# A change to a kernel

A Trainium2 kernel in raw Bass. Each change is traced through the code before it is run; then its result is given, and at the end why.

## The inputs

From the reference program:

~~~python
D_MODEL = 1024
BATCH = 1
SEQ = 256
DEPTH = 2
GRID_W = 64
CTX_LEN = 256
N_EVEN = (DEPTH + 1) // 2
N_ODD = DEPTH // 2
HEAD_DIM = 64
BLK = 128
A_HEADS = 4
A_DIM = 128
A_WIDTH = A_HEADS * A_DIM
A_CHUNK = 64
B_HEADS = 8
B_KV = 2
B_WIN = 128
C_HEADS = 8
C_KV = 2
D_HEADS = 8
NA_ROWS = 8
NA_COLS = 16
MIX_WIDTH = A_WIDTH + B_HEADS * HEAD_DIM
D_FF = 2816
ROPE_THETA = 10000.0
EPS = 1e-6
NEG = -1e30
EVEN_SPLITS = (A_WIDTH, A_WIDTH, A_WIDTH, A_WIDTH, 4 * A_HEADS, B_HEADS * HEAD_DIM, B_KV * HEAD_DIM, B_KV * HEAD_DIM)
ODD_SPLITS = (C_HEADS * HEAD_DIM, C_KV * HEAD_DIM, C_KV * HEAD_DIM, D_HEADS * HEAD_DIM, D_HEADS * HEAD_DIM, D_HEADS * HEAD_DIM)
EVEN_COLS = sum(EVEN_SPLITS)
ODD_COLS = sum(ODD_SPLITS)
f32 = jnp.float32
PLE_DIM = 256
BLOCK = 128
N_MIXERS = 3
LN_EPS = 1e-5
DEEPNORM_ALPHA = (2 * DEPTH) ** 0.25
DEEPNORM_BETA = (8 * DEPTH) ** -0.25
A_GROUPS = ((128, 1), (512, 4), (2048, 16))
A_HEADS_2 = D_MODEL // HEAD_DIM
B_KV_HEADS = 2
C_N_SEL = 16
def setup_inputs(seed=0):
    out = dict(first_inputs(seed))
    for name, value in second_inputs(seed + 1).items():
        if name != "x":
            out[name + "_2"] = value
    return out
def setup_inputs(seed=0):
    import zlib
    import numpy as np
    out = dict(_drawn_inputs(seed))
    spreads = {}
    factors = {'ada_b': 2.951,
     'norm_g': 8.0,
     'ffn_conv_b': 8.0,
     'mlstm_head_g': 8.0,
     'swa_qk_g': 8.0,
     'swa_sink': 8.0,
     'gqa_qk_g': 8.0,
     'na_qk_g': 8.0,
     'na_rpb': 8.0,
     'b_sinks_2': 8.0}
    for name, (base, spread) in spreads.items():
        noise = np.random.default_rng([zlib.crc32(name.encode()), seed]).standard_normal(out[name].shape)
        drawn = base * np.exp(spread * noise) if base else spread * noise
        out[name] = jnp.asarray(drawn.astype(out[name].dtype))
    for name, factor in factors.items():
        out[name] = (out[name] * factor).astype(out[name].dtype)
    return out
~~~

## The kernel

This version passes the check below. Parts that the changes do not touch are left out, as marked.

~~~python
import concourse.bass as bass
from concourse import mybir
D = 1024
KD = D // 128
SEQ = 256
CTX = 256
TOK = CTX + SEQ
LAT = slice(CTX, TOK)
HD = 64
AH, AD = 4, 128
FF = 2816
FB = FF // 128
DFT = FB // 2
GROUPS = ((128, 1), (512, 4), (2048, 16))
NG = len(GROUPS)
# ... lines 16 to 29 left out
C_TRI, C_SEL, C_END = 2176, 2432, 2944
V_C, V_ADAB, V_NG, V_CONV = 0, 16, 112, 144
V_GB, V_HG, V_SWA, V_GQA, V_NA = 496, 500, 504, 506, 508
V_SINK, V_BSINK, V_LNG, V_LNB, V_END = 510, 518, 534, 550, 566
MK_BAND, MK_A, MK_B, MK_NA, MK_END = 0, 1024, 2176, 2560, 3072
class Mark:
    def __init__(self, eng, n, loop):
        self.eng, self.n, self.loop = eng, n, loop
    def value(self):
        if self.loop is None:
            return self.n
        if self.loop.open:
            return self.loop.i * self.loop.per[self.eng.name] + self.n
        return self.n + (self.loop.trips - 1) * self.loop.per[self.eng.name]
class Engine:
    def __init__(self, ctl, name, eng, sem, step=1):
        self.ctl, self.name, self.eng, self.sem, self.step = ctl, name, eng, sem, step
        self.n, self.seen = 0, {}
    def wait(self, *marks):
        need = {}
        for m in marks:
            for x in (m if isinstance(m, (list, tuple)) else [m]):
                if x is not None:
                    need.setdefault(x.eng.name, []).append(x)
        loop = self.ctl.loop
        for name in sorted(need):
            if loop is not None and name in loop.per:
                ms = [m for m in need[name] if m.loop is loop]
                if not ms:
                    continue
                top = max(ms, key=lambda m: m.n)
                key = top.n
            else:
                top = max(need[name], key=lambda m: m.value())
                key = top.value()
            if self.seen.get(name, -1) >= key:
                continue
            self.seen[name] = key
            self.eng.wait_ge(top.eng.sem, top.value())
    def count(self, ins):
        ins.then_inc(self.sem, self.step)
        self.n += self.step
        return Mark(self, self.n, self.ctl.loop if self.ctl.loop and self.name in self.ctl.loop.per else None)
    def __call__(self, op, *args, after=(), **kw):
        self.wait(*after)
        return self.count(op(*args, **kw))
class Moments(dict):
    def __missing__(self, name):
        return []
    def __setitem__(self, name, marks):
        super().__setitem__(name, list(marks) if isinstance(marks, (list, tuple)) else [marks])
# ... lines 81 to 86 left out
NAMES = ("pe", "dve", "act", "pool")
class Ctl:
    def __init__(self, nc, plan):
        self.nc, self.plan, self.at, self.loop, self.nloop = nc, plan, Moments(), None, 0
        self.engines = {}
    def engine(self, name, eng, step=1):
# ... lines 93 to 98 stand in the diff
        for e in es:
            e.wait(*marks)
# ... lines 101 to 112 stand in the diff
        base = {n: self.engines[n].n for n in NAMES}
        for n in NAMES:
            self.engines[n].seen = {}
        kinds = tuple({"pe": ET.PE, "dve": ET.DVE, "act": ET.Activation, "pool": ET.Pool}[n] for n in NAMES)
        with self.nc.Fori(0, trips, engines=kinds) as i:
            loop.i = i
            self.loop = loop
            for name, back in plan["keep"].items():
                self.at[name] = [Mark(self.engines[n], base[n] + off - loop.per[n], loop) for n, off in back]
            body(i)
            self.loop = None
        keep = {name: [(m.eng.name, m.n - base[m.eng.name]) for m in ms
                       if m.loop is loop and m.n > base[m.eng.name]] for name, ms in self.at.items()}
        self.plan[self.nloop] = {"per": {n: self.engines[n].n - base[n] for n in NAMES}, "keep": keep}
        loop.open = False
        for n in NAMES:
            e = self.engines[n]
            e.n = base[n] + trips * loop.per[n]
            e.seen = {}
        self.nloop += 1
class Ring:
    def __init__(self, ctl, sp, region):
        self.ctl, self.sp, self.region = ctl, sp, region
        self.sems = [ctl.nc.alloc_semaphore(f"w{s}") for s in range(PLACES)]
# ... lines 137 to 139 left out
class Stage:
# ... lines 141 to 144 left out
        self.marks = [None] * self.slots
    def place(self, s):
        return self.ring.region[:, s * self.width:(s + 1) * self.width]
    def take(self, s, engine):
        loop = self.ring.ctl.loop
        value = 16 * (self.ring.uses[s] + 1)
        engine.eng.wait_ge(self.ring.sems[s], value if loop is None else loop.i * 16 + value)
        return self.place(s).rearrange("p (k n) -> p k n", n=128)
    def used(self, s, mark):
        self.marks[s] = mark
    def stream(self):
        ring, sp = self.ring, self.ring.sp
        for s in range(self.slots):
            lo, hi = s * self.width, (s + 1) * self.width
            for n, a, b, m in ring.held:
                if n == s or (a < hi and b > lo):
                    v = m.value()
                    if v > ring.seen.get(m.eng.name, 0):
                        ring.seen[m.eng.name] = v
                        sp.wait_ge(m.eng.sem, v)
            arr, at = self.src[s]
            sp.dma_start(self.place(s), arr[at, :, :]).then_inc(ring.sems[s], 16)
        if self.trips > 1:
            with sp.Fori(0, self.trips - 1) as i:
                for s in range(self.slots):
                    m = self.marks[s]
                    sp.wait_ge(m.eng.sem, i * m.loop.per[m.eng.name] + m.n)
                    arr, at = self.src[s]
                    src = arr[bass.ds(i * self.step[s] + (self.step[s] + at), 1), :, :]
# ... lines 174 to 176 left out
        ring.held += [(s, s * self.width, (s + 1) * self.width, self.marks[s]) for s in range(self.slots)]
        for s in range(self.slots):
            ring.uses[s] += self.trips
def in_order(arr, slots, trips, tiles, ring, at=0):
    return Stage(ring, [(arr, at + s) for s in range(slots)], tiles, trips, [slots] * slots)
def build(nc, plan, d, out):
    ctl = Ctl(nc, plan)
    at = ctl.at
# ... lines 185 to 192 stand in the diff
    H = sb("h", KD * TOK)
    MIX = sb("mix", KD * TOK)
    BIG = sb("big", FB * TOK)
    SCR = sb("scratch", SCRATCH)
    region = sb("ring", RING)
    CT = sb("consts", C_END)
    VT = sb("vectors", V_END)
    CREP = sb("cond_rows", 2 * D)
    JUNK = sb("junk", D)
    MOD = sb("mod", 2 * 48 * 2)
    SM = sb("stats", 64)
    EPS = sb("eps", 2)
    ps = nc.alloc_psum_tensor("ps", [128, 8 * 512], F32)[:, :]
    BANK = [ps[:, 512 * b:512 * b + 512] for b in range(8)]
    def free(b):
        return f"bank {b} read"
    ring = Ring(ctl, sp, region)
    def v3(ap, n):
        return ap.rearrange("p (a n) -> p a n", n=n)
    arena = {"big": [BIG, 0, FB * TOK], "scr": [SCR, 0, SCRATCH]}
    def new_stage():
        ctl.fence()
        arena["big"][1] = arena["scr"][1] = 0
    def take(where, name, n):
        a = arena[where]
        assert a[1] + n <= a[2], (where, a[1], n)
        a[1] += n
# ... lines 220 to 257 stand in the diff
            PE.wait(at[free(b)])
            for k in range(KD):
                ins = te.matmul(BANK[b][0:2, 128 * (s % 4):128 * (s % 4) + 128], cs.ap[:, 2 * k:2 * k + 2],
                                w[:, k, :], start=k == 0, stop=k == KD - 1)
            m = PE.count(ins)
            st.used(s, m)
            if s % 4 == 3:
                at[free(b)] = A(sc.activation, rows2.ap[0:2, bass.ds(i * 1024 + 512 * b, 512)], BANK[b][0:2, :],
# ... lines 266 to 271 stand in the diff
    m = PE.count(ins)
    V(ve.tensor_tensor, v3(MOD[:, 0:2 * NF], 2), v3(BANK[2][:, 0:2 * NF], 2),
      VT[:, V_ADAB:V_ADAB + NF].rearrange("p (a b) -> p a b", b=1).broadcast_to([128, NF, 2]), ALU.add, after=[m])
    ADA = Area("mod sums", SM[:, 40:56])
    def ada_rest(st, slots, block, i, step):
        n = len(slots)
        for j, s in enumerate(slots):
            w = st.take(s, V).rearrange("p k n -> p (k n)")
            for c in range(2):
                m = V(ve.tensor_tensor_reduce, out=JUNK, in0=w, in1=CREP[:, c * D:c * D + D], scale=1.0,
                      scalar=0.0, op0=ALU.mult, op1=ALU.add, accum_out=ADA.ap[:, 2 * j + c:2 * j + c + 1],
                      after=[at["mod sums taken"], at["junk"]])
                at["junk"] = m
            st.used(s, m)
        bias = VT[:, bass.ds(i * step + (V_ADAB + block), n)]
        at["mod sums taken"] = V(ve.tensor_tensor, v3(MOD[:, bass.ds(i * (2 * step) + 2 * block, 2 * n)], 2),
                                 v3(ADA.ap[:, 0:2 * n], 2),
                                 bias.rearrange("p (a b) -> p a b", b=1).broadcast_to([128, n, 2]), ALU.add,
                                 after=[m])
# ... lines 291 to 293 left out
    def modulate(layer, half, lo, n, acc):
# ... lines 295 to 305 left out
        for k in range(KD):
            e, fn = (G, po.tensor_tensor) if k % 4 == 3 else (V, ve.tensor_tensor)
            mm = e(fn, hv[:, k, lo:lo + n], xv[:, k, lo:lo + n], rs.ap, ALU.mult, after=[m])
# ... lines 309 to 317 left out
    def product(st, s, rhs, b, n):
        w = st.take(s, PE)
        PE.wait(at[free(b)])
        for k in range(KD):
            ins = te.matmul(BANK[b][:, 0:n], w[:, k, :], rhs(k), start=k == 0, stop=k == KD - 1)
        m = PE.count(ins)
        st.used(s, m)
        return m
    def product_tokens(st, s, lhs, n, b):
        w = st.take(s, PE)
        PE.wait(at[free(b)])
        for t in range(n // 128):
            for k in range(KD):
                ins = te.matmul(BANK[b][:, 128 * t:128 * t + 128], lhs(k)[:, 128 * t:128 * t + 128], w[:, k, :],
                                start=k == 0, stop=k == KD - 1)
        m = PE.count(ins)
        st.used(s, m)
        return m
    def hk(lo, n):
        return lambda k: H[:, k * TOK + lo:k * TOK + lo + n]
# ... lines 338 to 342 left out
    def norm_finish(b, work, n, g, dst, sq):
        PE.wait(at[sq.name + " ready"], at[free(work)])
        m = PE.count(te.matmul(BANK[work][:, 0:n], blk, sq.ap[:, 0:n], start=True, stop=True))
        m = A(sc.activation, sq.ap[:, 0:n], BANK[work][:, 0:n], ACT.Ln, bias=EPS[:, 0:1], after=[m])
        at[free(work)] = m
# ... lines 348 to 350 left out
        at[free(b)] = m
        at[sq.name + " free"] = m
        at[dst.name + " ready"] = m
    def rotate(dst, lo, cos, sin, perm, work, tmp):
        y, n = dst.ap[:, lo:lo + SEQ], SEQ
        PE.wait(at[dst.name + " ready"], at[free(work)])
        mp = PE.count(te.matmul(BANK[work][:, 0:n], CT[:, perm:perm + 128], y, start=True, stop=True))
        mt = V(ve.tensor_tensor, tmp.ap[:, 0:n], BANK[work][:, 0:n], CT[:, sin:sin + n], ALU.mult,
               after=[mp, at[tmp.name + " free"]])
        at[free(work)] = mt
        mm = G(po.tensor_tensor, y, y, CT[:, cos:cos + n], ALU.mult, after=[mp, at[dst.name + " ready"]])
        md = G(po.tensor_tensor, y, y, tmp.ap[:, 0:n], ALU.add, after=[mm, mt])
        at[tmp.name + " free"] = md
        at[dst.name + " ready"] = md
    ROPE1 = (C_COS1, C_SIN1, C_PERM1)
    ROPE2 = (C_COS2, C_SIN2, C_PERM2)
    def scores(units, after):
        PE.wait(*after)
        for u in units:
            for q, k, b, c, n in u["qk"]:
                PE.wait(at[free(b)])
                ins = te.matmul(BANK[b][:, c:c + n], q, k, start=True, stop=True)
            m = PE.count(ins)
            for o in units:
                if o is u or "s" in o and o["banks"][0] == u["banks"][0]:
                    o["s"] = m
# ... lines 377 to 385 stand in the diff
                V(ve.memset, SM[:, 56:57], 0.0,
                  after=[u["s"], at[P.name + " free"], at[f"stats {j} free"], u.get("mask_ready"), at["cell"]])
                m = V(ve.tensor_tensor_reduce, out=P.ap[:, 0:n], in0=u["span"], in1=u["mask"], scale=1.0,
                      scalar=-3e38, op0=ALU.add, op1=ALU.max, accum_out=mx)
                at["cell"] = m
                for b in u["banks"]:
                    at[free(b)] = m
# ... lines 393 to 409 stand in the diff
            if u["mask"] is None:
                for b in u["banks"]:
                    at[free(b)] = me
# ... lines 413 to 426 stand in the diff
            for g0 in range(0, u["n"] // 128, 4):
                tb, pt = tbanks[turns[0] % len(tbanks)], PT[turns[0] % len(PT)]
                turns[0] += 1
                nk = min(4, u["n"] // 128 - g0)
                PE.wait(u["exp"][0], at[free(tb)])
# ... lines 432 to 439 left out
                else:
                    m = A(sc.activation, pt.ap[:, 0:128 * nk], BANK[tb][:, 0:128 * nk], ACT.Copy,
                          after=[m, at[pt.name + " free"]])
                at[free(tb)] = m
                u.setdefault("pt", []).append((pt, g0, nk, m))
        def times(u):
            PE.wait(at[free(ob)])
            last = u["n"] // 128 - 1
            for pt, g0, nk, m in u["pt"]:
                PE.wait(m)
                for c in range(nk):
                    ins = te.matmul(BANK[ob][:, HD * u["col"]:HD * u["col"] + HD],
# ... lines 452 to 456 left out
        for j in range(len(units) + 1):
            if j < len(units):
                turn(units[j])
            if extra:
# ... lines 461 to 473 stand in the diff
        PE.wait(at[O.name + " ready"], at[free(b)])
        for t in range(tiles):
            ins = te.transpose(BANK[b][:, 128 * t:128 * t + 128], O.ap[:, 128 * t:128 * t + 128], ident)
        m = PE.count(ins)
        at[O.name + " free"] = m
# ... lines 479 to 488 stand in the diff
        sq = [take("scr", f"square {e}", n) for e in range(2)]
        G(po.memset, acc.ap, 0.0)
        segs = [0, 1] if n == TOK else [1]
        def body(i):
            for e in range(4):
                PE.wait(at[free(e)])
# ... lines 495 to 502 left out
                marks = []
                for s in segs:
                    c0 = s * 256 if n == TOK else 0
                    gate = MOD[:, bass.ds(i * 8 + (layer * 96 + part * 16 + 2 * e + s), 1)]
                    xa = X[:, bass.ds(i * (4 * TOK) + (e * TOK + lo + c0), 256)]
                    marks.append(V(ve.scalar_tensor_tensor, xa, BANK[e][:, c0:c0 + 256], gate, xa,
# ... lines 509 to 521 left out
    def ffn(layer, lo, n, acc):
# ... lines 523 to 531 left out
        st = Stage(ring, src, KD, FB // 2, step)
        def body(i):
            for e in range(2):
# ... lines 535 to 551 left out
                sg = ys[4 * e + 1]
# ... lines 553 to 568 left out
    MREP = take("big", "maxima", 8 * TOK)
    GT = take("scr", "gates", 4 * 128)
    EM = take("scr", "exp(-m)", 32)
    MASK = take("scr", "mask", 1024)
    t1, t2 = take("scr", "t1", TOK), take("scr", "t2", TOK)
    mask_m = DM(po.dma_start, MASK.ap, d["masks"][:, MK_BAND:MK_BAND + 1024])
    st = in_order(d["even_pre"], 3, 1, KD, ring)
# ... lines 576 to 578 left out
    mv = product_tokens(st, 2, hk(0, TOK), TOK, 2)
# ... lines 580 to 593 left out
    for dr, (gi, gf) in enumerate((("if", "ff"), ("ib", "fb"))):
# ... lines 595 to 612 left out
        M = rows[6 + dr]
# ... lines 614 to 618 left out
        ms = V(ve.tensor_tensor, s1, s1, M, ALU.add, after=[m])
        turned.append(V(ve.tensor_copy, GR.ap[64 * dr + 32:64 * dr + 36, :], s1, after=[ms, m0]))
        for h in range(AH):
            b = 4 + h
            PE.wait(at[free(b)], m)
            mp = PE.count(te.matmul(BANK[b], CT[0:4, C_SEL + 128 * h:C_SEL + 128 * h + 128], M, start=True,
                                    stop=True))
            dst = MREP.ap[:, (dr * AH + h) * TOK:(dr * AH + h + 1) * TOK]
# ... lines 627 to 629 left out
    PE.wait(turned, at[free(0)])
    for t in range(4):
        mp = PE.count(te.transpose(BANK[0][:, 128 * t:128 * t + 128], GR.ap[:, 128 * t:128 * t + 128], ident))
    mm = V(ve.tensor_copy, GT.ap, BANK[0], after=[mp])
# ... lines 634 to 637 left out
    for e in (PE, V, A, G):
        e.wait(mask_m)
# ... lines 640 to 643 left out
    PT = [take("scr", f"PT {j}", 512) for j in range(2)]
    O = take("scr", "O", 512)
    aq, ak, sg = take("scr", "aq", TOK), take("scr", "ak", TOK), take("scr", "sigmoid", TOK)
    av = take("scr", "av", 4 * 129)
# ... lines 648 to 653 left out
    st = Stage(ring, [(d["even"], s) for s in range(5)] + [(d["ada_rest"], s) for s in range(8)], KD, AH,
               [5] * 5 + [8] * 8)
# ... lines 656 to 658 left out
    def even_body(i):
        mq = product(st, 0, hk(0, TOK), 6, TOK)
        norm_start(6, TOK, t1, mq)
        wm = {}
        for dr in range(2):
            pos = 0
            for s in range(4):
                col = GT.ap[:, bass.ds(i + (128 * s + 64 * dr), 1)]
                for lo, n in reach[dr][s]:
                    W = SW[dr].ap[:, pos:pos + n]
                    m = V(ve.tensor_scalar, W, MREP.ap[:, bass.ds(i * TOK + (dr * AH * TOK + lo), n)], col, 0.0,
                          ALU.subtract, ALU.max, after=[at[SW[dr].name + " free"]])
                    m = A(sc.activation, W, W, ACT.Exp, scale=-1.0, after=[m])
                    if lo <= 128 * s < lo + n:
                        o = pos + 128 * s - lo
                        m = G(po.tensor_tensor, SW[dr].ap[:, o:o + 128], SW[dr].ap[:, o:o + 128],
# ... lines 675 to 680 stand in the diff
        aq_ready = m
        norm_finish(6, 5, TOK, gq.ap, q0, t1)
        m = product(st, 2, hk(0, TOK), 7, TOK)
        m = A(sc.activation, ak.ap, BANK[7], ACT.Copy, scale=AD ** -0.5, after=[m, at["ak free"]])
# ... lines 685 to 694 stand in the diff
        for s in range(4):
            b, c, first = QK[s]
            PE.wait(at[free(b)])
            ins = te.matmul(BANK[b][:, c:c + 512 - first], ak.ap[:, 128 * s:128 * s + 128], aq.ap[:, first:512],
                            start=True, stop=True)
            ms.append(PE.count(ins))
        at["aq free"] = at["ak free"] = ms[-1]
        place = {}
        for dr in range(2):
            pos = 0
            for s in range(4):
                b, c, first = QK[s]
                for lo, n in reach[dr][s]:
                    W = SW[dr].ap[:, pos:pos + n]
                    m = V(ve.tensor_tensor, W, BANK[b][:, c + lo - first:c + lo - first + n], W, ALU.mult,
                          after=[wm[(dr, s, lo)], ms[3 if s > 1 else s]])
                    at[free(b)] = m
# ... lines 712 to 719 stand in the diff
            for e in range(2):
                pr = slice(64 * e, 64 * e + 64)
                for t in range(2):
                    nk = 512 if lat else 256
                    b, c = (((3, 4), (0, 1))[e][t], 0) if lat else ((2, 5)[e], 256 * t)
                    qc = CTX * lat + 128 * t
                    units.append(dict(qk=[(q0.ap[pr, qc:qc + 128], K0.ap[pr, 0:nk], b, c, nk)],
                                      banks=[b], span=BANK[b][:, c:c + nk], n=nk,
                                      mask=MASK.ap[:, 512 * t:512 * t + 512] if lat else None,
                                      sink=sinks[e], P=Ps[4 * (1 - lat) + 2 * e + t], col=2 * (2 * lat + t) + e,
# ... lines 730 to 739 stand in the diff
                for s in src:
                    ap, m = place[(dr, s, t)]
                    PE.wait(m)
                    ins = te.matmul(BANK[b][:, 256 * dr:256 * dr + 129], ap, vv[:, s, :], start=s == src[0],
                                    stop=s == src[-1])
            mp = PE.count(ins)
            de = v3(dn.ap[:, 4 * t:4 * t + 2], 1)
            m = A(sc.activation, de, v3(BANK[b], 256)[:, :, 128:129], ACT.Abs, after=[mp, at["h free"]])
            em = v3(EM.ap, 4)[:, 2 * t:2 * t + 2, bass.ds(i, 1)]
            m = V(ve.tensor_tensor, de, de, em, ALU.max, after=[m])
            m = V(ve.reciprocal, dn.ap[:, 4 * t:4 * t + 2], dn.ap[:, 4 * t:4 * t + 2], after=[m])
            h = hs.ap[:, 128 * t:128 * t + 128]
            m = V(ve.tensor_scalar, h, BANK[b][:, 0:128], dn.ap[:, 4 * t:4 * t + 1], None, ALU.mult,
                  after=[m, at["h free"]])
            m = V(ve.scalar_tensor_tensor, h, BANK[b][:, 256:384], dn.ap[:, 4 * t + 1:4 * t + 2], h, ALU.mult,
                  ALU.add, after=[m])
            at[free(b)] = m
            ss, rr = dn.ap[:, 4 * t + 2:4 * t + 3], dn.ap[:, 4 * t + 3:4 * t + 4]
            ma = A(sc.activation, qa.ap, h, ACT.Square, accum_out=ss, after=[m, at["squares"]])
            at["squares"] = ma
            ma = A(sc.activation, ss, ss, ACT.Ln, bias=EPS[:, 0:1], scale=1.0 / AD, after=[ma])
            ma = A(sc.activation, rr, ss, ACT.Exp, scale=-0.5, after=[ma])
            hm.append(V(ve.tensor_scalar, h, h, rr, None, ALU.mult, after=[ma]))
            return mp
# ... lines 764 to 774 stand in the diff
        m = PE.count(ins)
        at["h free"] = m
        m = V(ve.scalar_tensor_tensor, MIX[:, bass.ds(i * TOK, TOK)], BANK[5],
# ... lines 778 to 784 stand in the diff
    acc = out_product([(d["wout0"], s) for s in range(4)] + [(d["ada_rest"], 32), (d["ada_rest"], 33)],
                      [4] * 4 + [2] * 2, KD, 0, 2, 0, TOK, lambda k: MIX[:, k * TOK:(k + 1) * TOK],
                      ada=lambda st, i: ada_rest(st, [4, 5], 48, i, 2))
    acc = ffn(0, 0, TOK, acc)
    modulate(1, 0, 0, TOK, acc)
    K1, V1 = take("big", "keys", TOK), take("big", "values", TOK)
    t1, t2, t3 = (take("big", f"t{j}", TOK) for j in (1, 2, 3))
    q1, q2, k2, v2 = (take("big", f, n) for f, n in (("q1", SEQ), ("q2", SEQ), ("k2", TOK), ("v2", TOK)))
    Ps = [take("big", f"P {j}", 512) for j in range(8)]
    PT = [take("scr", f"PT {j}", 512) for j in range(2)]
    O, O2 = take("scr", "O", SEQ), take("scr", "O2", SEQ)
    NB = take("big", "bias", 4 * 512)
    CM = take("scr", "column mask", 512)
    gq = take("scr", "q gains", 2)
    V(ve.tensor_scalar, gq.ap[:, 0:1], VT[:, V_GQA:V_GQA + 1], HD ** -0.5, None, ALU.mult)
    V(ve.tensor_scalar, gq.ap[:, 1:2], VT[:, V_NA:V_NA + 1], HD ** -0.5, None, ALU.mult)
    G(po.memset, NB.ap, 0.0)
    mm = DM(po.dma_start, CM.ap, d["masks"][:, MK_NA:MK_NA + 512])
    for e in (PE, V, A, G):
        e.wait(mm)
    st = in_order(d["odd_pre"], 2, 1, KD, ring)
# ... lines 806 to 809 left out
    A(sc.activation, V1.ap, BANK[2], ACT.Copy, after=[m])
    rotate(K1, CTX, *ROPE1, 1, t2)
    st.stream()
    st = in_order(d["odd"], 4, 4, KD, ring)
    bias_sem = nc.alloc_semaphore("na_bias")
    def odd_body(i):
        G.wait(at["bias free"])
        for e in range(2):
            for t in range(2):
                for r in range(2):
                    row = 2 * t + r
                    dst = NB.ap[64 * r:64 * r + 64, 512 * (2 * e + t) + 256:512 * (2 * e + t) + 512]
                    src = d["rpb"][bass.ds(i * 2 + e, 1), 3 - row:7 - row, :, :].rearrange("a r c k -> (a c) r k")
                    po.dma_start(v3(dst, 64), src).then_inc(bias_sem, 16)
        m = product(st, 0, hk(256, SEQ), 6, SEQ)
        norm_start(6, SEQ, t1, m)
        m = product(st, 1, hk(256, SEQ), 7, SEQ)
        norm_start(7, SEQ, t2, m)
        norm_finish(6, 5, SEQ, gq.ap[:, 0:1], q1, t1)
        m = product(st, 2, hk(0, TOK), 4, TOK)
# ... lines 830 to 838 stand in the diff
            dst = NB.ap[:, 512 * j + 256:512 * j + 512]
            mm.append(G(po.tensor_tensor, dst, dst, CM.ap[:, 256:512], ALU.add))
        def head_units(e, q, K, Vv, banks, P0, masks):
            pr, us = slice(64 * e, 64 * e + 64), []
            for t in range(2):
                b, j = banks[t], 2 * e + t
                us.append(dict(qk=[(q.ap[pr, 128 * t:128 * t + 128], K.ap[pr, :], b, 0, 512)],
                               banks=[b], span=BANK[b], n=512, sink=None, P=Ps[P0 + j], col=2 * t + e,
                               mask=NB.ap[:, 512 * j:512 * j + 512] if masks else None,
                               mask_ready=mm[j] if masks else None,
                               v=[Vv.ap[:, 128 * c + 64 * e:128 * c + 64 * e + 64] for c in range(4)]))
            return us
        glob = head_units(0, q1, K1, V1, (0, 1), 0, False) + head_units(1, q1, K1, V1, (2, 3), 0, False)
# ... lines 852 to 863 stand in the diff
        PE.wait(v2_ready)
        weigh(near, [6, 7], PT, 5, O2)
        at["v2 free"] = Mark(PE, PE.n, ctl.loop)
        m = turn_out(O2, 4, 2)
        at[free(4)] = V(ve.tensor_copy, MIX[:, bass.ds(i * TOK + 4 * TOK, SEQ)], BANK[4][:, 0:SEQ], after=[m])
    ctl.run(4, odd_body)
# ... lines 870 to 875 left out
    def copy_out(b, dst, m):
        at[free(b)] = A(sc.activation, dst.ap[:, 0:SEQ], BANK[b][:, 0:SEQ], ACT.Copy,
                        after=[m, at[dst.name + " free"]])
        at[dst.name + " ready"] = at[free(b)]
    def silu(b, z, sgm, m):
# ... lines 881 to 887 stand in the diff
        new_stage()
        log_exp_tables()
        qs = [take("scr", f"q{g}", SEQ) for g in range(NG)]
        ks = [take("scr", f"k{g}", SEQ) for g in range(NG)]
        vs = [take("scr", f"v{g}", SEQ) for g in range(NG)]
        tmps = [take("scr", f"tmp{g}", SEQ) for g in range(2)]
        sgm, z, O = take("scr", "sigmoid", SEQ), take("scr", "z", SEQ), take("scr", "O", SEQ)
        Ps = [take("big", f"P {j}", n) for j, n in enumerate((384, 768, 384, 768))]
        MASK = take("big", "mask", 1152)
        PT = [take("big", f"PT {j}", 512) for j in range(4)]
        mm = DM(po.dma_start, MASK.ap, d["masks"][:, MK_A:MK_A + 1152])
        for e in (PE, V, A, G):
            e.wait(mm)
        st = in_order(d["a_in"], 3 * NG + 1, KD, KD, ring)
        def body(i):
            qk = [x for g in range(NG) for x in (qs[g], ks[g])]
            for n in range(2 * NG):
                m = product(st, n, xk, 6 + n % 2, SEQ)
# ... lines 906 to 909 left out
            for g in range(NG):
# ... lines 911 to 917 left out
                if g == 1:
                    units = []
                    for e in range(2):
                        pr = slice(64 * e, 64 * e + 64)
                        for t in range(2):
                            nk = 128 * (t + 1)
                            pairs = [(qs[j].ap[pr, 128 * t:128 * t + 128], ks[j].ap[pr, 0:nk],
                                      3 * e + t * (1 + j * nk // 512), j * nk % 512, nk) for j in range(NG)]
                            base = 512 * (3 * e + t)
                            units.append(dict(qk=pairs, banks=[3 * e] if t == 0 else [3 * e + 1, 3 * e + 2],
                                              span=ps[:, base:base + NG * nk], n=NG * nk,
                                              mask=MASK.ap[:, 384 * t:384 * t + NG * nk], sink=None,
                                              P=Ps[2 * e + t], col=2 * t + e,
                                              v=[vs[j].ap[:, 128 * c + 64 * e:128 * c + 64 * e + 64]
                                                 for j in range(NG) for c in range(t + 1)]))
                    m = scores(units, [at[x.name + " ready"] for x in qk])
                    for x in qk:
                        at[x.name + " free"] = m
                    softmax(units, HD ** -0.5)
            m = product(st, 3 * NG, xk, 7, SEQ)
            silu(7, z, sgm, m)
            PE.wait(vm)
            weigh(units, [6, 7], PT, 0, O)
# ... lines 941 to 946 stand in the diff
        ctl.run(KD, body)
        st.stream()
    def mixer_b():
        new_stage()
        log_exp_tables()
        K, Vv = take("scr", "keys", SEQ), take("scr", "values", SEQ)
        two = range(2)
        qs, tmps, sgms, zs, Os = ([take("scr", f"{n}{f}", SEQ) for f in two] for n in ("q", "tmp", "sigmoid", "z", "O"))
        Ps = [take("big", f"P {j}", n) for j, n in enumerate((128, 256, 128, 256) * 2)]
        MASK = take("big", "mask", 384)
        PT = [take("big", f"PT {j}", 512) for j in two]
        mm = DM(po.dma_start, MASK.ap, d["masks"][:, MK_B:MK_B + 384])
        for e in (PE, V, A, G):
            e.wait(mm)
        st = in_order(d["b_pre"], 2, 1, KD, ring)
        m = product(st, 0, xk, 0, SEQ)
        copy_out(0, K, m)
        m = product_tokens(st, 1, xk, SEQ, 2)
        A(sc.activation, Vv.ap, BANK[2][:, 0:SEQ], ACT.Copy, after=[m])
        rotate(K, 0, *ROPE2, 1, tmps[0])
        st.stream()
        st = in_order(d["b_in"], 4, 4, KD, ring)
        def body(i):
            units = []
            for f in two:
                units.append([])
                for e in range(2):
                    pr = slice(64 * e, 64 * e + 64)
                    for t in range(2):
                        nk = 128 * (t + 1)
                        b, c = 2 * f + e, 128 * t
                        units[f].append(dict(qk=[(qs[f].ap[pr, 128 * t:128 * t + 128], K.ap[pr, 0:nk], b, c, nk)],
                                             banks=[b], span=BANK[b][:, c:c + nk], n=nk,
                                             mask=MASK.ap[:, c:c + nk],
                                             sink=VT[:, bass.ds(i * 4 + (V_BSINK + 2 * f + e), 1)],
                                             P=Ps[4 * f + 2 * e + t], col=2 * t + e,
                                             v=[Vv.ap[:, 128 * c2 + 64 * e:128 * c2 + 64 * e + 64]
# ... lines 984 to 993 stand in the diff
            copy_out(6, qs[0], product(st, 0, xk, 6, SEQ))
            silu(7, zs[0], sgms[0], product(st, 1, xk, 7, SEQ))
# ... lines 996 to 1005 stand in the diff
    def close_layer(layer, dram_out, dram_ple):
        st = in_order(dram_out, 4, 2, KD, ring)
        def body(i):
            for e in range(4):
                m = product(st, e, lambda k: MIX[:, k * TOK:k * TOK + SEQ], e, SEQ)
                xa = X[:, bass.ds(i * (4 * TOK) + (e * TOK + 256), 256)]
                at[free(e)] = V(ve.scalar_tensor_tensor, xa, xa, ALPHA, BANK[e][:, 0:SEQ], ALU.mult, ALU.add,
                                after=[m])
        ctl.run(2, body)
        st.stream()
        new_stage()
        mu, rs = take("scr", "mean", SEQ), take("scr", "rsqrt", SEQ)
        sq = take("big", "squares", KD * SEQ).ap
        y = take("big", "y", KD * SEQ).ap
        tmps = [take("scr", f"gate {e}", SEQ) for e in range(4)]
        mp = DM(po.dma_start, pT, d["p"])
# ... lines 1022 to 1025 left out
        for k in range(KD):
# ... lines 1027 to 1029 left out
            PE.wait(mk)
# ... lines 1031 to 1043 left out
        PE.wait(mp)
        sc.preload_act_table(ACT.Sigmoid)
        st = in_order(dram_ple, 4, 2, KD + PLEK, ring)
        def ple(i):
            for e in range(4):
                w = st.take(e, PE)
                PE.wait(at[free(e)])
# ... lines 1051 to 1071 left out
    sp.wait_ge(G.sem, G.n)
    DB(sp.dma_start, out, xv[:, :, LAT])
    sp.wait_ge(DB.sem, DB.n)
def layout(a):
# ... lines 1076 to 1092 left out
    cond = np.stack([a["c_ctx"], a["c"][0]])
    out["cond"] = np.broadcast_to(cond.reshape(1, 2 * D), (128, 2 * D))
    x0 = np.concatenate([a["ctx"][0], a["x"][0]])
    out["x0"] = fm(x0)
    W = a["even_w_in"][0]
    aq, ak, av, ao, bq, bk, bv = (W[:, s:e] for s, e in ((0, 512), (512, 1024), (1024, 1536), (1536, 2048),
# ... lines 1099 to 1115 left out
    W = a["odd_w_in"][0]
# ... lines 1117 to 1119 left out
    W = rows(a["a_w_in_2"][0])
# ... lines 1121 to 1124 left out
    W = a["b_w_in_2"][0]
# ... lines 1126 to 1195 left out
    cs = np.clip(col - 8, 0, 48)
# ... lines 1197 to 1199 left out
def kernel(**inputs):
# ... lines 1201 to 1204 left out
    plan = {}
# ... lines 1206 to 1213 left out
~~~

## The check

Each version is built for the chip and then run in the instruction-level simulator with its race detector on. The run must end, and the outputs must be finite and agree with the reference within bounds. A version can fail by a data race, a semaphore race, a deadlock, NaN or inf, wrong values, a read of memory that it has not written, or a refusal by the build. The simulator fills memory that was never written with NaN and refuses most reads of bytes that still belong to an earlier tile.

## Change 1, to the kernel above

~~~diff
--- before.py
+++ after.py
@@ -93,6 +93,11 @@
         e = Engine(self, name, eng, self.nc.alloc_semaphore("done_" + name), step)
         self.engines[name] = e
         return e
+    def lift(self):
+        for n in NAMES:
+            e = self.engines[n]
+            e.n = max([p["per"][n] for p in self.plan.values()], default=0) + 1
+            e.eng.sem_inc(e.sem, e.n)
     def fence(self):
         es = [self.engines[n] for n in NAMES]
         marks = [Mark(e, e.n, None) for e in es if e.n]
@@ -101,12 +106,6 @@
         self.at.clear()
     def run(self, trips, body):
         plan = self.plan.get(self.nloop, {"per": {n: 40 for n in NAMES}, "keep": {}})
-        for n in NAMES:
-            e = self.engines[n]
-            lift = plan["per"][n] + 1 - e.n
-            if lift > 0:
-                e.eng.sem_inc(e.sem, lift)
-                e.n += lift
         self.fence()
         loop = Loop(trips)
         loop.per = dict(plan["per"])
@@ -185,8 +184,10 @@
     te, ve, sc, po, sp = nc.tensor, nc.vector, nc.scalar, nc.gpsimd, nc.sync
     PE, V, A, G = (ctl.engine(n, e) for n, e in (("pe", te), ("dve", ve), ("act", sc), ("pool", po)))
     DC = ctl.engine("dma_const", sc, 16)
+    DX = ctl.engine("dma_x", sc, 16)
     DM = ctl.engine("dma_mask", po, 16)
     DB = ctl.engine("dma_out", sp, 16)
+    ctl.lift()
     def sb(name, n):
         return nc.alloc_sbuf_tensor(name, [128, n], F32)[:, :]
     X = sb("x", KD * TOK)
@@ -220,38 +221,31 @@
         return Area(name, a[0][:, a[1] - n:a[1]])
     ident, mean_d, blk = CT[:, C_IDENT:C_IDENT + 128], CT[:, C_MEAN:C_MEAN + 128], CT[:, C_BLK:C_BLK + 128]
     xv, hv = v3(X, TOK), v3(H, TOK)
-    DC(sc.dma_start, VT, d["vectors"])
-    DC(sc.dma_start, CT, d["consts"])
-    DC(sc.dma_start, CREP, d["cond"])
-    loaded = DC(sc.dma_start, X, d["x0"])
+    vectors_in = DC(sc.dma_start, VT, d["vectors"])
     G(po.memset, EPS[:, 0:1], RMS_EPS)
     G(po.memset, EPS[:, 1:2], LN_EPS)
     for e in (PE, V, A, G):
-        e.wait(loaded)
-    ctl.fence()
+        e.wait(vectors_in)
     def log_exp_tables():
         sc.preload_act_table_set("natural_log_exp_and_others")
     cs = take("scr", "cond", 16)
-    ready = [A(sc.activation, cs.ap, VT[:, V_C:V_C + 16], ACT.Silu),
-             A(sc.activation, CREP, CREP, ACT.Silu)]
-    log_exp_tables()
+    ready = A(sc.activation, cs.ap, VT[:, V_C:V_C + 16], ACT.Silu)
+    tokens_in = DX(sc.dma_start, X, d["x0"])
+    DC(sc.dma_start, CT, d["consts"])
+    loaded = DC(sc.dma_start, CREP, d["cond"])
     ACC = take("scr", "square sum", TOK)
-    sqs = [take("scr", f"square {e}", TOK) for e in range(2)]
-    for k in range(KD):
-        sq = sqs[k % 2]
-        m = A(sc.activation, sq.ap, xv[:, k, :], ACT.Square, after=[at[f"square {k % 2} added"]])
-        if k == 0:
-            m = G(po.tensor_copy, ACC.ap, sq.ap, after=[m])
-        else:
-            m = G(po.tensor_tensor, ACC.ap, ACC.ap, sq.ap, ALU.add, after=[m, at["square sum"]])
-        at[f"square {k % 2} added"] = m
-        at["square sum"] = m
-    acc_ready = m
+    sqx = take("scr", "square", TOK)
+    V(ve.memset, ACC.ap, 0.0)
     NF = 2 * KD
     st = in_order(d["ada_first"], 8, 2, KD, ring)
     rows2 = take("scr", "mod rows", NF * 128)
     PE.wait(ready)
     def ada_first(i):
+        V.eng.wait_ge(DX.sem, tokens_in.value())
+        for e in range(4):
+            xe = X[:, bass.ds(i * (4 * TOK) + e * TOK, TOK)]
+            m = V(ve.tensor_tensor, sqx.ap, xe, xe, ALU.mult, after=[at["square sum"]])
+            at["square sum"] = V(ve.tensor_tensor, ACC.ap, ACC.ap, sqx.ap, ALU.add, after=[m])
         for s in range(8):
             w = st.take(s, PE)
             b = s // 4
@@ -266,6 +260,9 @@
                                 ACT.Copy, after=[m])
     ctl.run(2, ada_first)
     st.stream()
+    for e in (PE, V, A, G):
+        e.wait(loaded, tokens_in)
+    A(sc.activation, CREP, CREP, ACT.Silu)
     PE.wait(at[free(0)], at[free(1)])
     for j in range(NF):
         ins = te.transpose(BANK[2][:, 2 * j:2 * j + 2], rows2.ap[0:2, 128 * j:128 * j + 128], ident[0:2, 0:2])
@@ -377,9 +374,12 @@
         return m
     def stats(j):
         return [SM[:, 5 * j + x:5 * j + x + 1] for x in range(5)]
-    def softmax(units, scale=1.0):
+    def softmax(units, scale=1.0, first_stats=0):
         first = []
-        for j, u in enumerate(units):
+        for i, u in enumerate(units):
+            u["j"] = first_stats + i
+        for u in units:
+            j = u["j"]
             mx = stats(j)[0]
             n, P = u["n"], u["P"]
             if u["mask"] is not None:
@@ -393,17 +393,17 @@
             else:
                 m = V(ve.reduce_max, mx, u["span"], AX.X, after=[u["s"], at[f"stats {j} free"]])
             first.append(m)
-        for j, u in enumerate(units):
+        for i, u in enumerate(units):
             n, P = u["n"], u["P"]
-            mx, nm, l, e, r = stats(j)
+            mx, nm, l, e, r = stats(u["j"])
             shared = [first[o] for o, other in enumerate(units) if other["banks"][0] == u["banks"][0]]
             src = P.ap[:, 0:n] if u["mask"] is not None else u["span"]
             if u["sink"] is None:
-                m = V(ve.tensor_scalar, nm, mx, -scale, None, ALU.mult, after=[first[j]])
+                m = V(ve.tensor_scalar, nm, mx, -scale, None, ALU.mult, after=[first[i]])
             elif scale == 1.0:
-                m = V(ve.tensor_scalar, nm, mx, u["sink"], -1.0, ALU.max, ALU.mult, after=[first[j]])
+                m = V(ve.tensor_scalar, nm, mx, u["sink"], -1.0, ALU.max, ALU.mult, after=[first[i]])
             else:
-                m = V(ve.tensor_scalar, nm, mx, scale, u["sink"], ALU.mult, ALU.max, after=[first[j]])
+                m = V(ve.tensor_scalar, nm, mx, scale, u["sink"], ALU.mult, ALU.max, after=[first[i]])
                 m = V(ve.tensor_scalar, nm, nm, -1.0, None, ALU.mult, after=[m])
             me = A(sc.activation, P.ap[:, 0:n], src, ACT.Exp, bias=nm, scale=scale, accum_out=l,
                    after=[m, shared, at[P.name + " free"]])
@@ -413,14 +413,6 @@
             u["exp"] = [me]
             if u["sink"] is not None:
                 u["exp"].append(A(sc.activation, e, u["sink"], ACT.Exp, bias=nm, after=[m]))
-        for j, u in enumerate(units):
-            mx, nm, l, e, r = stats(j)
-            if u["sink"] is not None:
-                m = V(ve.tensor_tensor, l, l, e, ALU.add, after=[u["exp"]])
-                m = V(ve.reciprocal, r, l, after=[m])
-            else:
-                m = V(ve.reciprocal, r, l, after=[u["exp"]])
-            u["r"], u["sums"] = r, m
     def weigh(units, tbanks, PT, ob, O, meanwhile=()):
         turns, extra = [0], list(meanwhile)
         def turn(u):
@@ -461,13 +453,19 @@
                 extra.pop(0)()
             if j:
                 m = times(units[j - 1])
-        marks = []
-        for j, u in enumerate(units):
+        for u in units:
+            mx, nm, l, e, r = stats(u["j"])
+            if u["sink"] is not None:
+                ms = V(ve.tensor_tensor, l, l, e, ALU.add, after=[u["exp"]])
+                ms = V(ve.reciprocal, r, l, after=[ms])
+            else:
+                ms = V(ve.reciprocal, r, l, after=[u["exp"]])
+            u["r"], u["sums"] = r, ms
+        for u in units:
             cols = slice(HD * u["col"], HD * u["col"] + HD)
             mm = V(ve.tensor_scalar, O.ap[:, cols], BANK[ob][:, cols], u["r"], None, ALU.mult,
                    after=[m, u["sums"], at[O.name + " free"]])
-            at[f"stats {j} free"] = mm
-            marks.append(mm)
+            at[f"stats {u['j']} free"] = mm
         at[free(ob)] = mm
         at[O.name + " ready"] = mm
     def turn_out(O, b, tiles):
@@ -479,10 +477,11 @@
         return m
     def sigmoid(b, n, dst, m):
         m = A(sc.activation, dst.ap[:, 0:n], BANK[b][:, 0:n], ACT.Exp, scale=-1.0, after=[m, at[dst.name + " free"]])
-        m2 = V(ve.tensor_scalar, dst.ap[:, 0:n], dst.ap[:, 0:n], 1.0, None, ALU.add, after=[m])
-        m2 = V(ve.reciprocal, dst.ap[:, 0:n], dst.ap[:, 0:n], after=[m2])
-        at[dst.name + " ready"] = m2
+        at[dst.name + " exp"] = m
         return m
+    def sigmoid_finish(dst, n):
+        m = V(ve.tensor_scalar, dst.ap[:, 0:n], dst.ap[:, 0:n], 1.0, None, ALU.add, after=[at[dst.name + " exp"]])
+        at[dst.name + " ready"] = V(ve.reciprocal, dst.ap[:, 0:n], dst.ap[:, 0:n], after=[m])
     def out_product(src, step, tiles, layer, part, lo, n, rhs, halves=1, ada=None):
         st = Stage(ring, src, tiles, 2, step)
         acc = take("scr", "square sum", n)
@@ -675,6 +674,7 @@
                               CT[:, C_TRI + 128 * dr:C_TRI + 128 * dr + 128], ALU.mult, after=[m])
                     wm[(dr, s, lo)] = m
                     pos += n
+        ada_rest(st, [5, 6], 16, i, 8)
         m = product(st, 1, hk(0, TOK), 7, TOK)
         m = A(sc.activation, aq.ap, BANK[7], ACT.Copy, after=[m, at["aq free"]])
         at[free(7)] = m
@@ -685,10 +685,7 @@
         at[free(7)] = m
         ak_ready = m
         rotate(q0, CTX, *ROPE1, 5, t2)
-        m = product_tokens(st, 3, hk(0, TOK), TOK, 6)
-        m = A(sc.activation, v3(av.ap, 129)[:, :, 0:128], v3(BANK[6], 128), ACT.Copy, after=[m, at["av free"]])
-        at[free(6)] = m
-        av_ready = m
+        ada_rest(st, [7, 8], 18, i, 8)
         QK = [(0, 0, 0), (1, 0, 0), (2, 0, 256), (2, 256, 256)]
         PE.wait(aq_ready, ak_ready)
         ms = []
@@ -712,8 +709,11 @@
                     for t in range(lo // 128, (lo + n) // 128):
                         place[(dr, s, t)] = (SW[dr].ap[:, pos + 128 * t - lo:pos + 128 * t - lo + 128], m)
                     pos += n
-        m = product(st, 4, hk(0, TOK), 7, TOK)
-        at[free(7)] = sigmoid(7, TOK, sg, m)
+        m = product_tokens(st, 3, hk(0, TOK), TOK, 6)
+        m = A(sc.activation, v3(av.ap, 129)[:, :, 0:128], v3(BANK[6], 128), ACT.Copy, after=[m, at["av free"]])
+        at[free(6)] = m
+        av_ready = m
+        ada_rest(st, [9, 10], 20, i, 8)
         units = []
         sinks = [VT[:, bass.ds(i * 2 + (V_SINK + e), 1)] for e in range(2)]
         for lat in (1, 0):
@@ -730,10 +730,12 @@
                                       v=[V0.ap[:, 128 * c2 + 64 * e:128 * c2 + 64 * e + 64] for c2 in range(nk // 128)]))
         at["q free"] = scores(units, [at["q ready"]])
         softmax(units)
+        m = product(st, 4, hk(0, TOK), 7, TOK)
+        at[free(7)] = sigmoid(7, TOK, sg, m)
         vv = v3(av.ap, 129)
         hm = []
         def numerators(t):
-            b = 6 + t % 2
+            b = (6, 0, 1, 7)[t]
             PE.wait(at[free(b)], av_ready)
             for dr in range(2):
                 src = [s for s in range(4) if (dr, s, t) in place]
@@ -764,11 +766,11 @@
         for t in range(4):
             mp = numerators(t)
         at["av free"] = at[SW[0].name + " free"] = at[SW[1].name + " free"] = mp
-        ada_rest(st, [5, 6], 16, i, 8)
         weigh(units, [6, 7], PT, 3, O)
         m = turn_out(O, 4, 4)
         m = V(ve.tensor_copy, MIX[:, bass.ds(i * TOK + 4 * TOK, TOK)], BANK[4], after=[m])
         at[free(4)] = m
+        sigmoid_finish(sg, TOK)
         PE.wait(hm, at[free(5)])
         for t in range(4):
             ins = te.transpose(BANK[5][:, 128 * t:128 * t + 128], hs.ap[:, 128 * t:128 * t + 128], ident)
@@ -778,7 +780,7 @@
               VT[:, bass.ds(i + V_HG, 1)], sg.ap, ALU.mult, ALU.mult, after=[m, at["sigmoid ready"]])
         at["sigmoid free"] = m
         at[free(5)] = m
-        ada_rest(st, [7, 8, 9, 10, 11, 12], 18, i, 8)
+        ada_rest(st, [11, 12], 22, i, 8)
     ctl.run(AH, even_body)
     st.stream()
     new_stage()
@@ -830,9 +832,6 @@
         rotate(q1, 0, *ROPE1, 5, t3)
         norm_start(4, TOK, t1, m)
         norm_finish(7, 5, SEQ, gq.ap[:, 1:2], q2, t2)
-        mv = product_tokens(st, 3, hk(0, TOK), TOK, 6)
-        at[free(6)] = A(sc.activation, v2.ap, BANK[6], ACT.Copy, after=[mv, at["v2 free"]])
-        v2_ready = at[free(6)]
         G.eng.wait_ge(bias_sem, i * 128 + 128)
         mm = []
         for j in range(4):
@@ -852,12 +851,16 @@
         at["q1 free"] = scores(glob, [at["q1 ready"]])
         norm_finish(4, 5, TOK, VT[:, V_NA + 1:V_NA + 2], k2, t1)
         softmax(glob)
-        weigh(glob[0:2], [6, 7], PT, 5, O)
+        mv = product_tokens(st, 3, hk(0, TOK), TOK, 6)
+        at[free(6)] = A(sc.activation, v2.ap, BANK[6], ACT.Copy, after=[mv, at["v2 free"]])
+        v2_ready = at[free(6)]
         near = head_units(0, q2, k2, v2, (0, 1), 4, True) + head_units(1, q2, k2, v2, (2, 3), 4, True)
-        m = scores(near, [at["q2 ready"], at["k2 ready"]])
-        at["q2 free"] = at["k2 free"] = m
-        weigh(glob[2:4], [6, 7], PT, 5, O)
-        softmax(near)
+        scores(near[0:2], [at["q2 ready"], at["k2 ready"]])
+        softmax(near[0:2], first_stats=4)
+        weigh(glob[0:2], [7, 6], PT, 5, O)
+        at["q2 free"] = at["k2 free"] = scores(near[2:4], [])
+        softmax(near[2:4], first_stats=6)
+        weigh(glob[2:4], [7, 6], PT, 5, O)
         at["bias free"] = Mark(V, V.n, ctl.loop)
         m = turn_out(O, 4, 2)
         at[free(4)] = V(ve.tensor_copy, MIX[:, bass.ds(i * TOK, SEQ)], BANK[4][:, 0:SEQ], after=[m])
@@ -881,7 +884,11 @@
         sigmoid(b, SEQ, sgm, m)
         m = A(sc.activation, z.ap, BANK[b][:, 0:SEQ], ACT.Copy, after=[m, at[z.name + " free"]])
         at[free(b)] = m
-        m = G(po.tensor_tensor, z.ap, z.ap, sgm.ap, ALU.mult, after=[m, at[sgm.name + " ready"]])
+        at[z.name + " copied"] = m
+    def silu_finish(z, sgm):
+        sigmoid_finish(sgm, SEQ)
+        m = G(po.tensor_tensor, z.ap, z.ap, sgm.ap, ALU.mult,
+              after=[at[z.name + " copied"], at[sgm.name + " ready"]])
         at[sgm.name + " free"] = m
         at[z.name + " ready"] = m
     def mixer_a():
@@ -941,6 +948,7 @@
             for v in vs:
                 at[v.name + " free"] = Mark(PE, PE.n, ctl.loop)
             m = turn_out(O, 1, 2)
+            silu_finish(z, sgm)
             m = V(ve.tensor_tensor, MIX[:, bass.ds(i * TOK, SEQ)], BANK[1][:, 0:SEQ], z.ap, ALU.mult,
                   after=[m, at["z ready"]])
             at[free(1)] = at["z free"] = m
@@ -984,10 +992,11 @@
                                                 for c2 in range(t + 1)]))
             def attend(f):
                 at[f"q{f} free"] = scores(units[f], [at[f"q{f} ready"]])
-                softmax(units[f], HD ** -0.5)
+                softmax(units[f], HD ** -0.5, first_stats=4 * f)
             def finish(f):
                 weigh(units[f], [6, 7], PT, 4, Os[f])
                 m = turn_out(Os[f], 5, 2)
+                silu_finish(zs[f], sgms[f])
                 m = V(ve.tensor_tensor, MIX[:, bass.ds(i * (2 * TOK) + f * TOK, SEQ)], BANK[5][:, 0:SEQ],
                       zs[f].ap, ALU.mult, after=[m, at[f"z{f} ready"]])
                 at[free(5)] = at[f"z{f} free"] = m
@@ -996,10 +1005,10 @@
             rotate(qs[0], 0, *ROPE2, 5, tmps[0])
             copy_out(6, qs[1], product(st, 2, xk, 6, SEQ))
             attend(0)
+            rotate(qs[1], 0, *ROPE2, 5, tmps[1])
             silu(7, zs[1], sgms[1], product(st, 3, xk, 7, SEQ))
-            rotate(qs[1], 0, *ROPE2, 5, tmps[1])
+            attend(1)
             finish(0)
-            attend(1)
             finish(1)
         ctl.run(4, body)
         st.stream()
~~~

### Trace

1. Hunks in order.
 - `Ctl.lift`: one `sem_inc` per compute engine at build start; the lift inside `run` goes.
 - Start: new `DX` semaphore for `X`; `DC` carries VT, CT, CREP; an early `ctl.fence()` and `log_exp_tables()` go. `ACC` is summed on V inside `ada_first` through `sqx`.
 - After that loop: waits for `loaded, tokens_in`, then the Silu of CREP.
 - `softmax(first_stats)`: column sets of SM chosen by `u["j"]`; the reciprocals move to `weigh`.
 - `sigmoid`/`sigmoid_finish`, `silu`/`silu_finish` are split.
 - `even_body`: ada slots 5–12 spread out, slot 3 and slot 4 products later, numerators in banks (6,0,1,7).
 - `odd_body`: v2 product later, `near` in two halves, tbanks [7,6].
 - `mixer_a`, `mixer_b`: finishes moved, `attend(1)` before `finish(0)`.

2. Lift. Can a carried mark fall to or below zero? `e.n = max(per)+1`, so every later loop has base ≥ per+1. A carried mark is `base + off - per` with off ≥ 1, so at least 2, and on trip 0 it is at most base, which is already due. With an empty plan n is 1 and `keep` is empty. `sem_inc` is first on each queue, and `ctl.lift()` follows the creation of all four engines. Closed; the repeated build that settles `plan` is left out.

3. DC. Could a wait of 16 be met by later DMAs? `vectors_in` is 16. PE, V, A and G wait for DC ≥ 16. ACT itself issues that wait before `DC(sc.dma_start, CT, ...)`, so no increment of the second or third DMA exists until all 16 of the first have landed. The later wait is 48, the sum of all three, so two in flight cannot satisfy it partly; the Trainium skill's DMA page states that only the full count means all the data has landed. DX has one DMA, and its wait is 16. No semaphore ambiguity remains.

4. First readers of X, CT, CREP. V reads X in the loop behind `V.eng.wait_ge(DX.sem, 16)`, repeated per trip and harmless. `ident` is first read by the PE transposes after the loop, behind `e.wait(loaded, tokens_in)`. CREP's Silu follows A's wait for 48. The printed readers of Silu'd CREP are in `ada_rest`, called inside loops that `run` fences first, and that fence includes A. `EPS` and `cs` are covered by the first `run` fence and by `PE.wait(ready)`.

5. The ACC loop. Trip 0: e=0 multiplies `X[:,0:512]` into `sqx`, then adds into ACC after m. e=1 rewrites `sqx` only after `at["square sum"]`, the add that read it. Eight V instructions per trip; trip 1 begins at offset 2048 and its first wait is the carried add of trip 0. The ACC memset precedes the run fence, where V waits on its own count. Eight blocks of 512 are covered, as `KD` is 8. `tensor_tensor` with both inputs the same SBUF slice starts both in one quadrant, so the VectorE hang does not apply.

6. Does removing `acc_ready`, `sqs` or `log_exp_tables()` leave a user? No printed line uses the first two; the first call of `modulate` is in left-out lines, and every printed call passes an Area. The table preload matters because a function missing from the active set gives wrong values without a fault. The Trainium skill's ScalarE page says the back end puts a load before each activation that needs one, so a lost preload costs time.

7. Stats. Does any set collide? Set j takes SM columns 5j to 5j+4. The largest j is 7, ending at column 39; ADA begins at 40 and the cell is 56. Even uses 0–7. Odd: glob 0–3, near 4–5 and 6–7. Mixer B: 0–3 and 4–7. The delayed reciprocal reads l and e after `u["exp"]`; the next writer of set j waits for `stats j free`, set after `u["sums"]`. In `weigh` the new loop assigns `ms`, so `m` still holds the last `times` mark for the reads of bank `ob`. Closed.

8. Even, ring. Slots [5,6],[7,8],[9,10],[11,12] go with blocks 16, 18, 20, 22 and step 8, so i=0 fills 16–23 and i=3 fills 40–47, as before. Can early ada deadlock with SP refilling in slot order? On trip 1, V wants slot 5, which SP loads after slots 0–4; their marks belong to trip 0 and need only work already queued earlier. On trip 3 the last refill needs trip 2 marks alone. No cycle. JUNK and ADA are guarded by `at["junk"]` and `at["mod sums taken"]`.

9. Even, banks.
 - Bank 6: read by norm_finish for q0, then slot 3 tokens, copied by A, then numerators(0). Each PE write waits `at[free(6)]`.
 - Banks 0 and 1: QK scores, read by V's W products over both directions (last mark kept), then latent scores, whose masked reduction on V sets free. The exponent reads P, not the bank. numerators(1) and (2) then wait on that V mark; their own final V read frees them for the next trip.
 - Bank 7: slot 2, then slot 4 after softmax, freed by A's Exp; numerators(3) waits for that mark.
 - Bank 3 for `weigh` and bank 4 for `turn_out` are freed by V's masked reductions. Bank 5 is freed by the last `me`, which through `shared` follows V's maxima there.
 The ACT Abs read in each numerators bank precedes the V mark that frees it. No bank is left unguarded.

10. Even, `sg`. Exp writes it after `at["sigmoid free"]`; `sigmoid_finish` waits on `at["sigmoid exp"]`, the same name, and the MIX product waits on `sigmoid ready`, set just above. `av_ready` is defined before `numerators`. `SW` and `av` are freed by the last numerators matmul, after all reads; PE matmuls complete in program order per the Trainium skill's TensorE page.

11. Odd.
 - v2's product takes slot 3 into bank 6 after norm_finish freed it; the copy waits `v2 free`, and PE waits `v2_ready` before weighing near.
 - `near[0:2]` reuses banks 0 and 1 after glob's exponents freed them, and waits q2 and k2 ready. `near[2:4]` passes `[]`: is readiness missing? It is the same PE queue, which already held the wait in this trip. Banks 2 and 3 are freed by glob's exponents.
 - P 4–7 are disjoint from P 0–3. Glob's two weighs write O columns 0,2 then 1,3; the second waits `free(5)`.
 - `bias free` is marked after both near reductions on V. `q2 free` and `k2 free` take the later scores mark.

12. Mixers. In A, `silu` leaves `z copied` and `sigmoid exp`; `silu_finish` runs before the MIX product waits on `z ready`. G's product waits both the A copy and V's reciprocal, SBUF only. In B, q1's rotation through bank 5 precedes `attend(1)`, whose scores wait `q1 ready`; banks 2 and 3 differ from `attend(0)`'s 0 and 1. Both halves' P and stats are distinct, so holding both open is safe. `finish(0)`'s `turn_out` waits `free(5)` from that rotation. Each wait on a mark names one issued earlier, so no deadlock arises among these waits.

13. A last question: does `ffn` call the split `sigmoid` and miss the finish? Its lines are left out, and no printed line shows a call; nothing can be rested on it.

14. Weighing. No printed line shows a fault. The riskiest new access is numerators(1) writing bank 0 after latent scores, closed by `at[free(b)] = m` in the masked branch and `PE.wait(at[free(b)], av_ready)`. The forecast is a pass, with the remaining doubt in left-out lines.

Verdict before the run: it passes the check (chance of passing: 83 in 100).

### Result

The version passed the check.

## Why change 1 passed

A near version failed with a semaphore race:

~~~text
SemaphoreRace: PE (I-63) waits for semaphore $102 done_act >= 1, which can be met by Activation (I-56) (incremented it to 1) and also by Activation (I-65) (incremented it to 3): on hardware the wait may pass after either.
~~~

From that version to this one:

~~~diff
--- before.py
+++ after.py
@@ -94,4 +94,9 @@
         self.engines[name] = e
         return e
+    def lift(self):
+        for n in NAMES:
+            e = self.engines[n]
+            e.n = max([p["per"][n] for p in self.plan.values()], default=0) + 1
+            e.eng.sem_inc(e.sem, e.n)
     def fence(self):
         es = [self.engines[n] for n in NAMES]
@@ -102,10 +107,4 @@
     def run(self, trips, body):
         plan = self.plan.get(self.nloop, {"per": {n: 40 for n in NAMES}, "keep": {}})
-        for n in NAMES:
-            e = self.engines[n]
-            lift = plan["per"][n] + 1 - e.n
-            if lift > 0:
-                e.eng.sem_inc(e.sem, lift)
-                e.n += lift
         self.fence()
         loop = Loop(trips)
@@ -186,6 +185,8 @@
     PE, V, A, G = (ctl.engine(n, e) for n, e in (("pe", te), ("dve", ve), ("act", sc), ("pool", po)))
     DC = ctl.engine("dma_const", sc, 16)
+    DX = ctl.engine("dma_x", sc, 16)
     DM = ctl.engine("dma_mask", po, 16)
     DB = ctl.engine("dma_out", sp, 16)
+    ctl.lift()
     def sb(name, n):
         return nc.alloc_sbuf_tensor(name, [128, n], F32)[:, :]
@@ -230,7 +231,7 @@
     cs = take("scr", "cond", 16)
     ready = A(sc.activation, cs.ap, VT[:, V_C:V_C + 16], ACT.Silu)
-    tokens_in = DM(po.dma_start, X, d["x0"], after=[ready])
-    DM(po.dma_start, CT, d["consts"])
-    loaded = DM(po.dma_start, CREP, d["cond"])
+    tokens_in = DX(sc.dma_start, X, d["x0"])
+    DC(sc.dma_start, CT, d["consts"])
+    loaded = DC(sc.dma_start, CREP, d["cond"])
     ACC = take("scr", "square sum", TOK)
     sqx = take("scr", "square", TOK)
@@ -241,5 +242,5 @@
     PE.wait(ready)
     def ada_first(i):
-        V.eng.wait_ge(DM.sem, tokens_in.value())
+        V.eng.wait_ge(DX.sem, tokens_in.value())
         for e in range(4):
             xe = X[:, bass.ds(i * (4 * TOK) + e * TOK, TOK)]
@@ -261,5 +262,5 @@
     st.stream()
     for e in (PE, V, A, G):
-        e.wait(loaded)
+        e.wait(loaded, tokens_in)
     A(sc.activation, CREP, CREP, ACT.Silu)
     PE.wait(at[free(0)], at[free(1)])
~~~

The delicate place is `PE.wait(ready)`, just before `ctl.run(2, ada_first)`. `ready` is now one activation, the Silu of `cs`.

In the near version, `run` itself raised the counters. `ada_first` has two counted activations per trip, so `lift = plan["per"][n] + 1 - e.n` was 2 + 1 - 1 = 2, and `sem_inc` took `done_act` from 1 to 3. That matches the message: PE waits for `>= 1`, reached by I-56 and also by I-65. Likely I-56 is the Silu and I-65 the `sem_inc`. The rule behind the message is that an increment which a wait did not count, but by which that wait could be met, must be ordered after the wait, or after the increments that the wait counted; the `sem_inc` was ordered after neither. The PSUM page gives the mechanism: sequencer-only semaphore operations wait for earlier instructions to be dispatched, not completed, so the lift could release PE while the Silu is in flight.

Here `ctl.lift()` runs before any counted instruction. It leaves `done_act` at the largest `per` plus 1, and `ready` is one above that, so the lift alone cannot satisfy the wait. `run` adds nothing later.

The kernel before change 1 had the same lift code. It was protected by ten earlier activations, two Silus and eight Squares: 3 - 10 is negative, so ACT got no lift there.

The trace in hindsight. The forecast was right. The nearest approach to the cause is step 2: "`sem_inc` is first on each queue". That is the protecting fact, but the step used it only to show that carried marks stay positive. It never set the lift removed from `run` against `PE.wait(ready)`, and step 14 named bank 0 as the riskiest access instead. Step 3 did treat semaphore ambiguity, for DMAs only: 16 for VT, then 48 after three DMAs, recounted correctly.

Step 6 says "every printed call passes an Area"; the one printed call takes `acc` from `ffn`, whose return is left out. Step 2's plan-settling builds and step 13's question about `ffn` also rest on left-out lines; in the simulator the pass shows neither broke the check. Chip behaviour was not run.

To carry over. When a counter is raised by a standalone `sem_inc` and work before it is reduced, recompute the raise and check whether any wait still pending on that semaphore could be met by it, when the raise is ordered neither after that wait nor after the increments that the wait counted; a raise placed before all counted work cannot meet waits set above it.
